# A change to a kernel

A Trainium2 kernel in raw Bass. Each change is traced through the code before it is run; then its result is given, and at the end why.

## The inputs

From the reference program:

~~~python
D_MODEL = 1024
BATCH = 1
SEQ = 256
DEPTH = 2
N_HEADS = 8
N_KV_HEADS = 2
HEAD_DIM = 64
ATTN_WIDTH = N_HEADS * HEAD_DIM
KV_WIDTH = N_KV_HEADS * HEAD_DIM
WINDOW = 128
ROT_DIM = HEAD_DIM // 4
ROPE_THETA = 500000.0
HGRN_HEADS = 4
HGRN_HEAD_DIM = 128
HGRN_WIDTH = HGRN_HEADS * HGRN_HEAD_DIM
CHUNK = 64
NORM_EPS = 1e-6
MASK_VALUE = -1e30
SPLITS = (ATTN_WIDTH, KV_WIDTH, KV_WIDTH, ATTN_WIDTH,
          HGRN_WIDTH, HGRN_WIDTH, HGRN_WIDTH, HGRN_WIDTH,
          D_MODEL, D_MODEL)
IN_WIDTH = 2 * ATTN_WIDTH + 2 * KV_WIDTH + 4 * HGRN_WIDTH + 2 * D_MODEL
DEPTH_2 = 1
N_ATT_HEADS = 8
ATT_WIDTH = N_ATT_HEADS * HEAD_DIM
Q_BLOCK = 128
CONV_WIDTH = 512
CONV_K = 3
N_GROUPS = 4
EXPERTS_PER_GROUP = 4
N_EXPERTS = N_GROUPS * EXPERTS_PER_GROUP
TOP_K_IN_GROUP = 2
D_EXPERT = 256
PLE_DIM = 256
EPS = 1e-6
NEG_INF = -1e30
PROJ_SIZES = (ATT_WIDTH, ATT_WIDTH, ATT_WIDTH, N_ATT_HEADS,
              CONV_WIDTH, CONV_WIDTH, CONV_WIDTH, D_MODEL, D_MODEL)
def setup_inputs(seed=0):
    out = dict(first_inputs(seed))
    for name, value in second_inputs(seed + 1).items():
        if name != "x":
            out[name + "_2"] = value
    return out
def setup_inputs(seed=0):
    import zlib
    import numpy as np
    out = dict(_drawn_inputs(seed))
    spreads = {}
    factors = {'attn_sinks': 8.0,
     'lb_logits': 6.515,
     'q_norm_g_2': 3.968,
     'k_norm_g_2': 4.785,
     'b_rg_2': 3.176,
     'b_re_2': 21.435,
     'ple_norm_g_2': 6.364}
    for name, (base, spread) in spreads.items():
        noise = np.random.default_rng([zlib.crc32(name.encode()), seed]).standard_normal(out[name].shape)
        drawn = base * np.exp(spread * noise) if base else spread * noise
        out[name] = __import__('jax').numpy.asarray(drawn.astype(out[name].dtype))
    for name, factor in factors.items():
        out[name] = (out[name] * factor).astype(out[name].dtype)
    return out
~~~

## The kernel

This version passes the check below. Parts that the changes do not touch are left out, as marked.

~~~python
from contextlib import ExitStack
import numpy as np
import concourse.bass as bass
from concourse import mybir
F32 = mybir.dt.float32
F32R = mybir.dt.float32r
I32 = mybir.dt.int32
U8 = mybir.dt.uint8
ALU = mybir.AluOpType
ACT = mybir.ActivationFunctionType
AX = mybir.AxisListType.X
P = 128
TT = 2
D = 1024
HEAD = 64
KT = D // P
W = 512
RING = 3
# ... lines 19 to 32 left out
NT1 = len(B1_TILES)
# ... lines 34 to 42 left out
T2 = 2 * NT1
TM = T2 + NT2
# ... lines 45 to 74 left out
        self.first = first
        n = len(names)
        self.per = [(n + (p == first)) // 2 for p in range(2)]
    def turn(self, name, layer=0):
        i = self.names.index(name)
        pair = (self.first + i) % 2
        return pair, layer * self.per[pair] + self.base[pair] + i // 2 + 1
# ... lines 82 to 90 left out
AUX1 = Turns(JOBS1, [0, 1], 1)
AUX2 = Turns(JOBS2, [AUX1.base[p] + 2 * AUX1.per[p] for p in range(2)], 1)
# ... lines 93 to 105 left out
def build(nc, A, out):
    ctx = ExitStack()
    with ctx:
# ... lines 109 to 129 left out
        a_tok = sb("a_tok", [P, TT, W])
        v_sb = sb("v_sb", [P, TT, P])
        vh = sb("vh", [P, TT, W])
        qTh = sb("qTh", [P, 1024])
# ... lines 134 to 153 left out
        gain = sb("gain", [P, KT])
# ... lines 155 to 218 left out
        k2 = kTh
# ... lines 220 to 248 left out
        by_size, minus_at, order, before = part(582, 4), part(586, 4), part(590, 4), part(594, 4)
# ... lines 250 to 255 left out
        mm = [ctx.enter_context(nc.psum_tensor(f"mm{i}", [P, 1024], F32)) for i in range(2)]
        aux = [ctx.enter_context(nc.psum_tensor(f"aux{i}", [P, 1024], F32)) for i in range(2)]
        raw_loaded = [sem(f"raw_loaded{i}") for i in range(RING + 1)]
        hi_split, lo_split, tile_done = sem("hi_split"), sem("lo_split"), sem("tile_done")
# ... lines 260 to 267 left out
        names = ("ident_ready", "iota_ready", "amask_ready", "cols_ready", "setup_pe", "lb_in", "lb_exp",
# ... lines 269 to 277 left out
                 "ffn_gain_in", "iota_done", "consts_ready", "ghot_ready", "rank_ready", "order_ready", "at_ready", "order_chain", "pick_ready", "slot_diag_ready",
# ... lines 279 to 285 stand in the diff
        def tile_width(tile):
# ... lines 287 to 296 left out
        def load_rows(engine, some, loaded):
            for name, src in some:
                a = COL_AT[name]
                dst = colrows[a:a + COL_COUNT[name], :]
                if src.shape[1] < P:
                    dst = dst.rearrange("r (two c) -> r two c", two=2)
                    src = src.unsqueeze(1).broadcast_to([1, 2, HEAD])
                engine.dma_start(dst, src).then_inc(loaded, 16)
# ... lines 305 to 310 left out
        def _(sp):
            def load(t, halves, sofar):
# ... lines 313 to 320 stand in the diff
                sp.dma_start(*second).then_inc(raw_loaded[slot(t)], 16)
            def halves(t, tile, layer=None):
                matrix, k0, nk, col, width = tile
                w = A[matrix] if layer is None else A[matrix][layer]
                src = w[k0 * P:(k0 + nk) * P, col:col + width].rearrange("(k p) n -> p k n", p=P)
                dst = raws[slot(t)][:, 0:nk * width].rearrange("p (k n) -> p k n", n=width)
                return [(dst[:, 0:nk // 2], src[:, 0:nk // 2]), (dst[:, nk // 2:nk], src[:, nk // 2:nk])]
            def load_late(t, halves_):
                if slot_before(t) is not None:
                    sp.wait_ge(lo_split, RING + slot_before(t) + 1)
                else:
                    sp.wait_ge(S["router_ready"], 1)
                for dst, src in halves_:
                    sp.dma_start(dst, src).then_inc(raw_loaded[slot(t)], 16)
            def expert_halves(t, e, part):
                if part == "down":
                    src = A["w_down_2"][e].rearrange("(p k) n -> p (k n)", k=2)
# ... lines 338 to 349 left out
            for h in range(2):
                sp.dma_start(f_bias[64 * h:64 * h + 8, :], A["b_f_2"].unsqueeze(1)).then_inc(S["f_bias_in"], 16)
            for a, n, src in ((8, 4, A["b_rg_2"]), (12, 16, A["b_re_2"])):
                sp.dma_start(bias[:, a:a + n], src.partition_broadcast(P)).then_inc(in_small, 16)
            sp.dma_start(wf[:], A["w_in_2"][:, 1536:1544].rearrange("(k p) n -> p k n", p=P)).then_inc(in_small, 16)
            sp.dma_start(wr[:, :, 0:4], A["w_rg_2"].rearrange("(k p) n -> p k n", p=P)).then_inc(in_small, 16)
            sp.dma_start(wr[:, :, 4:20], A["w_re_2"].rearrange("(k p) n -> p k n", p=P)).then_inc(in_small, 16)
            for i in range(NT2):
                load(T2 + i, halves(T2 + i, B2_TILES[i]), T2 + i)
                if i == 0:
                    sp.wait_ge(hT_lo_ready, 4 * KT)
                    sp.dma_start(fw, A["final_norm_w"].partition_broadcast(P)).then_inc(in_fw, 16)
                if i == 1:
                    sp.wait_ge(S["b_ready"], 2)
                    sp.dma_start(p_tok, A["p_2"].rearrange("(t p) n -> p t n", p=P)).then_inc(in_p, 16)
            src = A["w_ple_2"].rearrange("(k p) n -> p k n", p=P)
            dst = raws[slot(TM)].rearrange("p (k n) -> p k n", n=D)
            load_late(TM, [(dst[:, k], src[:, k]) for k in range(2)])
            sp.wait_ge(S["order_ready"], 1)
            first = []
            for key in EXPERT_TILES:
# ... lines 371 to 376 left out
                if t == TM + 1:
                    sp.wait_ge(lo_split, RING + slot_before(t) + 1)
                    for k in range(4):
                        for dst, src in pieces:
                            c = slice(k * 256, (k + 1) * 256)
                            sp.dma_start(dst[:, c], src[:, c]).then_inc(S["first_loaded%d" % k], 16)
                    sp.sem_inc(raw_loaded[slot(t)], 32)
# ... lines 384 to 387 left out
            for c in range(2):
                for tt in range(TT):
                    sp.wait_ge(S["final_ready"], 2 * c + tt + 1)
                    sp.dma_start(out[tt * P:(tt + 1) * P, c * W:(c + 1) * W], x[:, tt, c * W:(c + 1) * W]
                                 ).then_inc(S["out_done"], 16)
            sp.wait_ge(S["out_done"], 64)
        @block.gpsimd
        def _(pool):
            angle_count = [0]
            def step(ins):
                angle_count[0] += 1
                ins.then_inc(S["angle_chain"], 1)
                pool.wait_ge(S["angle_chain"], angle_count[0])
# ... lines 401 to 456 left out
            pool.affine_select(out=sel3, in_=sel3, compare_op=ALU.not_equal, fill=-1.0, base=-64,
                               pattern=[[-1, 8], [0, P]], channel_multiplier=1).then_inc(S["selneg_ready"], 1)
            pool.affine_select(out=tri[:, 0:P], in_=tri[:, 0:P], compare_op=ALU.is_ge, fill=0.0, base=0,
                               pattern=[[1, P]], channel_multiplier=-1).then_inc(S["tri_ready"], 1)
# ... lines 461 to 473 left out
        def _(pe):
# ... lines 475 to 486 left out
            def use_tile(t, sofar, body, n, width=2048, first_half=None):
                if first_half is None:
                    pe.wait_ge(lo_split, sofar + (RING + 1))
                body(tile_parts(t, n, width)).then_inc(tile_done, 1)
# ... lines 491 to 495 left out
            def first_products(dst, w, acts, acts_wait, first_half):
                pe.wait_ge(S["half_hi"], first_half)
# ... lines 498 to 504 left out
                pe.wait_ge(S["half_lo"], first_half)
# ... lines 506 to 509 left out
            def group_T(tiles, first, sofar, acts, turn, acts_wait=None, between=None, mid=None, first_half=None):
                pair, value = turn
                pe.wait_ge(mm_free[pair], value)
                for j in range(len(tiles)):
                    def body(parts):
                        for k in range(4):
                            if first_half is not None and j == 0 and k == 2:
# ... lines 517 to 522 stand in the diff
                                continue
                            if acts_wait is not None:
                                acts_wait(j * 4 + k)
                            for c in range(4):
                                last = products_T(mm[pair][:, c * 256:(c + 1) * 256], parts, k, c,
# ... lines 528 to 534 stand in the diff
                pair, value = turn
                banks, free = (aux, aux_free) if in_aux else (mm, mm_free)
                n_tiles = len(tiles)
                for j, tile in enumerate(tiles):
                    nk, n = tile[2], tile[4]
                    if j == 0:
# ... lines 541 to 550 stand in the diff
                                lhs_wait(j * 4 + k)
                            for tt in range(TT):
                                last = products(banks[pair][:, tt * W:tt * W + n], lhs, j * 4 + k, tt,
# ... lines 554 to 560 stand in the diff
                pair, value = turn
                pe.wait_ge(aux_free[pair], value)
# ... lines 563 to 574 left out
            def spread_r(turn, n):
                pe.wait_ge(S["diag_ready"], n)
                ps = begin(turn)
                for tt in range(TT):
                    last = pe.matmul(ps[:, tt * P:(tt + 1) * P], ones[:], diag[:, tt, :], start=True, stop=True)
                end(turn, last)
# ... lines 581 to 624 left out
            with pe.Fori(0, 2) as L:
                def job(name):
                    return AUX1.turn(name, L)
                def level(j):
                    name = f"L{j}"
                    pe.wait_ge(S["W_ready"], level_count(j, L))
                    ps = begin(job(name))
                    e = E[j % 2 == 0] if j != "pair" else None
                    if j == 8:
                        for h in range(4):
                            last = pe.matmul(ps[:, h * P:(h + 1) * P], e[:, h * 256:h * 256 + P],
                                             e[:, h * 256 + P:h * 256 + 256], start=True, stop=True)
                    else:
                        a, b = (fT, logf) if j == "pair" else (e, e)
                        for i in range(8):
                            last = pe.matmul(ps[:, i * P:(i + 1) * P], a[:, i * P:(i + 1) * P], b[:, i * P:(i + 1) * P],
                                             start=True, stop=True)
                    end(job(name), last)
# ... lines 643 to 671 left out
                def b_transposes():
                    pe.wait_ge(S["b_ready"], L + 1)
                    transposes(job("BT"), [b_tok[:, tt * W + c * P:tt * W + (c + 1) * P] for c in range(4) for tt in range(TT)])
                def a_transposes():
                    pe.wait_ge(S["a_ready"], L + 1)
                    transposes(job("AT"), [a_tok[:, tt, c * P:(c + 1) * P] for c in range(4) for tt in range(TT)])
                def col_transposes():
# ... lines 679 to 685 stand in the diff
                         14: [lambda: pvs(0), lambda: scores(2)],
                         15: [lambda: p_transposes(job("P1"), 1, L), lambda: level(7)],
                         16: [lambda: pvs(1), lambda: level(8)],
                         17: [lambda: p_transposes(job("P2"), 2, L), hgrn_out],
                         18: [lambda: pvs(2)], 19: [b_transposes], 20: [a_transposes],
                         28: [lambda: x_transposes(job("N0"), 0, L * 2 + 3)]}
                def between_from(first):
                    def between(j):
                        for f in after.get(first + j, ()):
# ... lines 695 to 697 left out
                for i, name in enumerate(GROUPS1[:11]):
                    form = group_T if name in ("fh", "qh", "ga0", "ga1", "gb0", "gb1") else group
# ... lines 700 to 706 stand in the diff
                for i, name in enumerate(("a0", "a1", "b0", "b1")):
# ... lines 708 to 711 left out
                    group_T(B1_TILES[t:t + 1], t, L * NT1 + t, aT if i < 2 else bT, MM1.turn(name, L))
                    t += 1
                for i, name in enumerate(("o0", "o1")):
                    group(B1_TILES[t:t + 2], t, L * NT1 + t, hT, AUX1.turn("O0", L) if i == 0 else MM1.turn(name, L),
                          hT_part(L * 2 + 1) if i == 0 else None, between_from(t), in_aux=i == 0)
                    if i == 0:
                        pe.sem_inc(aux_ready[AUX1.turn("O0")[0]], 1)
                    t += 2
            def job(name):
                return AUX2.turn(name)
# ... lines 722 to 735 left out
            def scores2(u):
                if u == 0:
# ... lines 738 to 740 left out
                    pe.wait_ge(S["selneg_ready"], 1)
# ... lines 742 to 754 left out
            after = {1: [forget_logits], 3: [lambda: spread_r(job("RB"), 3)], 4: [q2_transposes],
# ... lines 756 to 761 left out
            def between_from(first):
                def between(j):
                    for f in after.get(first + j, ()):
# ... lines 765 to 767 left out
            for i, name in enumerate(GROUPS2[:10]):
# ... lines 769 to 775 stand in the diff
                    pe.wait_ge(S["bT_lo_ready"], 3)
                if i == 2:
                    pe.wait_ge(S["aT_lo_ready"], 3)
                group_T(B2_TILES[t:t + 1], T2 + t, T2 + t, bT if i < 2 else aT, MM2.turn(name), between=between_from(t))
                t += 1
            for i, name in enumerate(("o0", "o1")):
                group(B2_TILES[t:t + 2], T2 + t, T2 + t, hT, MM2.turn(name), hT_part(5) if i == 0 else None,
# ... lines 783 to 813 left out
            pe.wait_ge(lo_split, TM + RING + 1)
# ... lines 815 to 846 left out
            def up(s, part):
                t = AT_TILE["up%d" % part, s]
                if s > 0:
                    pe.wait_ge(lo_split, t + RING + 1)
# ... lines 851 to 856 left out
                for k in range(4):
                    if s == 0:
                        pe.wait_ge(hT_lo_ready, 6 * KT + 4 * part + k + 1)
                        if k < 3:
                            pe.wait_ge(S["quarter_lo"], 3 * part + k + 1)
                        else:
                            pe.wait_ge(lo_split, t + RING + 1)
# ... lines 864 to 882 left out
            def down(s):
                t = AT_TILE["down", s]
                pe.wait_ge(lo_split, t + RING + 1)
# ... lines 886 to 925 left out
            for c in range(2):
                bank = aux[0] if c == 0 else mm[0]
                for j in range(2):
                    t = TG + 2 * c + j
                    def body(parts):
# ... lines 931 to 947 left out
        def _(act):
# ... lines 949 to 961 left out
            def hi(t, width, sofar, loads):
# ... lines 963 to 970 stand in the diff
                act.activation(w_hi[:, slot(t), 1024:2048], raw[:, slot(t), 1024:2048], ACT.Copy).then_inc(hi_split, 1)
            def squares(h, halves):
                if halves is not None:
# ... lines 974 to 985 left out
            def split_T(turn, h, gains, use):
                pair, value = turn
                act.wait_ge(aux_ready[pair], value)
                for k in range(4):
                    act.activation(hT_hi[:, 4 * h + k, :], aux[pair][:, k * 256:(k + 1) * 256], ACT.Copy,
                                   scale=gains[:, 4 * h + k:4 * h + k + 1]).then_inc(hT_hi_ready, 1)
            def exps(u, n, n_heads):
                act.wait_ge(S["S_ready"], n * 3 + (u + 1))
                w = 1024 // n_heads
                for i in range(n_heads):
                    src = s_ring[:, u % 2, i * w:(i + 1) * w]
# ... lines 997 to 1006 left out
            act.wait_ge(S["gain_now"], 1)
# ... lines 1008 to 1025 stand in the diff
                    act.activation(hst[:, 0:8], hst[:, 8:16], ACT.Exp).then_inc(S["lb_exp"], 1)
                squares(1, L * 2 + 2)
                root()
                def sigmoids():
                    act.wait_ge(S["layer_cols"], L + 1)
# ... lines 1031 to 1036 stand in the diff
                                             bias=lcols[:, h:h + 1])
                    ins.then_inc(S["log_ready"], 1)
                def mm_out(name, dst, event, func=ACT.Copy):
                    pair, value = MM1.turn(name, L)
                    act.wait_ge(S["r_ready"], L + 1)
                    act.wait_ge(tile_done, L * NT1 + (LAST1[name] + RING + 1))
# ... lines 1043 to 1045 left out
                def qh_silu():
                    act.wait_ge(S["qh_scaled"], L + 1)
                    act.activation(qTh[:], qTh[:], ACT.Silu).then_inc(S["qTh_ready"], 1)
# ... lines 1049 to 1051 left out
                def pair_exp():
# ... lines 1053 to 1066 left out
                def q_out():
                    pair, value = MM1.turn("q", L)
                    act.wait_ge(tile_done, L * NT1 + (LAST1["q"] + RING + 1))
# ... lines 1070 to 1092 left out
                def a_split():
                    pair, value = AUX1.turn("AT", L)
                    act.wait_ge(aux_ready[pair], value)
                    act.activation(aT_hi[:, :, :].rearrange("p a b -> p (a b)"), aux[pair][:, :], ACT.Copy
                                   ).then_inc(S["aT_hi_ready"], 1)
# ... lines 1098 to 1104 stand in the diff
                    10: [q_out, lambda: level_exp(5)],
# ... lines 1106 to 1120 left out
                    29: [lambda: act.wait_ge(S["gain_now"], L + 2), lambda: split_T(AUX1.turn("N0", L), 0, gain, L * 2 + 2),
                         lambda: squares(0, L * 2 + 3)],
                }
                for i in range(1, NT1):
                    layer_hi(i + 2)
                    if i == 6:
                        with act.If(L < 1):
                            act.wait_ge(S["rope_in"], 1)
                            act.activation(rope[:, :, :, :].rearrange("p a b c -> p (a b c)"),
                                           rope_t[:, 4:6, :, :].rearrange("p a b c -> p (a b c)"), ACT.Sin
# ... lines 1131 to 1136 stand in the diff
                hi(t, 2048, t, 32 * (t // RING + 1))
# ... lines 1138 to 1144 stand in the diff
            def second_root():
# ... lines 1146 to 1163 left out
            def head_norm(i, name):
                pair, value = MM2.turn(name)
                act.wait_ge(tile_done, LAST2[name] + RING + 1)
                act.wait_ge(S["r_ready"], 4)
                for tt in range(TT):
                    ins = act.activation(E[0][:, tt * W:(tt + 1) * W], mm[pair][:, tt * W:(tt + 1) * W], ACT.Square,
                                         scale=r[:, tt:tt + 1])
                ins.then_inc(S["qsq_ready"], 1)
                act.wait_ge(S["qss_ready"], i + 1)
                act.activation(st[:, 24:40], st[:, 8:24], ACT.Sqrt, bias=one[:, 0:1], scale=1.0 / 64
                               ).then_inc(S["qstd_ready"], 1)
# ... lines 1175 to 1234 left out
            for c in range(2):
                if c == 0:
                    act.wait_ge(S["ple_done"], 1)
                else:
                    act.wait_ge(tile_done, TM + RING + 1)
# ... lines 1240 to 1246 left out
            def high_quarter(t, k):
                ins = act.activation(quarter(his[slot(t)], k), quarter(raws[slot(t)], k), ACT.Copy)
                ins.then_inc(S["quarter_hi"] if k < 3 else hi_split, 1)
            for h in range(2):
                if h == 1:
                    act.wait_ge(tile_done, RING + slot_before(TM + 1) + 1)
# ... lines 1253 to 1259 left out
            act.wait_ge(raw_loaded[slot(TM + 2)], 32 * loads_of(TM + 2))
            act.wait_ge(tile_done, RING + slot_before(TM + 2) + 1)
# ... lines 1262 to 1266 left out
            def silu(s):
                act.wait_ge(tile_done, RING + AT_TILE["up1", s] + 1)
                for w in WINDOWS[s % 4]:
                    src = aux[0][:, w * W:w * W + 256] if s % 4 == 0 else aux[s % 2][:, 0:256]
# ... lines 1271 to 1277 left out
            def eT_high(s):
                act.wait_ge(S["eT_ready"], s + 1)
                dst, src = eT_part(bT_hi if s % 2 else aT_hi, s)
                act.activation(dst, src, ACT.Copy).then_inc(S["eT_hi_ready"], 1)
# ... lines 1282 to 1298 left out
            for h in range(2):
                squares(h, 9 + h)
                act.wait_ge(S["tail_T_ready"], h + 1)
                src = aux[1] if h == 0 else mm[1]
# ... lines 1303 to 1308 left out
            for c in range(2):
                for tt in range(TT):
# ... lines 1311 to 1314 left out
                    act.activation(pg[:, tt, c * W:(c + 1) * W], (aux[0] if c == 0 else mm[0])[:, tt * W:(tt + 1) * W],
                                   ACT.Sigmoid, scale=r[:, tt:tt + 1]).then_inc(S["pg_ready"], 1)
        @block.vector
        def _(dve):
# ... lines 1319 to 1337 left out
            def hold(ins):
                setup_count[0] += 1
                ins.then_inc(S["setup_chain"], 1)
                dve.wait_ge(S["setup_chain"], setup_count[0])
# ... lines 1342 to 1355 left out
            dve.sem_inc(lo_split, RING)
            def low(t, width, sofar):
# ... lines 1358 to 1367 stand in the diff
            link(dve.memset(one[:, 0:1], EPS))
# ... lines 1369 to 1387 left out
            def take_rB(turn):
                pair, value = turn
                dve.wait_ge(aux_ready[pair], value)
                ins = dve.tensor_copy(rB[:], aux[pair][:, 0:TT * P])
                release(ins, aux_free[pair], value)
# ... lines 1393 to 1400 left out
            def rest_T(turn, h, gains, use):
                pair, value = turn
                dve.wait_ge(aux_ready[pair], value)
                for k in range(4):
                    kk = 4 * h + k
                    if k % 2 == 0:
                        dve.wait_ge(hT_hi_ready, use * KT + (kk + 2))
                    dve.scalar_tensor_tensor(out=hT_lo[:, kk, :], in0=aux[pair][:, k * 256:(k + 1) * 256],
                                             scalar=gains[:, kk:kk + 1], in1=hT_hi[:, kk, :].bitcast(F32),
                                             op0=ALU.mult, op1=ALU.subtract).then_inc(hT_lo_ready, 1)
                dve.wait_ge(hT_lo_ready, use * KT + (4 * h + 4))
                dve.sem_inc(aux_free[pair], 1)
# ... lines 1413 to 1417 left out
            def softmax_in(u, n, turn, sinks):
# ... lines 1419 to 1425 left out
                src = aux[pair][:, :].rearrange("p (h k) -> p h k", h=nh)
# ... lines 1427 to 1470 left out
            def add_x(turn, done, c, banks=mm, free=mm_free):
                pair, value = turn
                dve.wait_ge(tile_done, done)
                cs = slice(c * W, (c + 1) * W)
# ... lines 1475 to 1485 stand in the diff
                dve.sem_inc(S["cols_ready"], 1)
# ... lines 1487 to 1514 left out
            dve.sem_clear(S["dve_chain"])
# ... lines 1516 to 1526 stand in the diff
                compute_r(L)
# ... lines 1528 to 1533 left out
                def by_feature_out(name, dst, event=None):
                    scaled(dst, MM1.turn(name, L), L * NT1 + (LAST1[name] + RING + 1), event)
                def f_clamp():
                    take_rB(AUX1.turn("RB", L))
# ... lines 1538 to 1549 stand in the diff
                        ins = dve.tensor_tensor_scan(pre[:, c], segment[:], logf[:, c], 0.0, ALU.mult, ALU.add)
                    link(ins)
                def pair_diffs():
# ... lines 1553 to 1557 left out
                def pair_factors():
# ... lines 1559 to 1561 left out
                    tt_(logf, logf, qTh[:, :], ALU.mult).then_inc(S["W_ready"], 1)
# ... lines 1563 to 1586 left out
                def level_factors(j):
# ... lines 1588 to 1593 left out
                    tt_(half(e, 1), half(e, 1), half(qTh[:, :], 1), ALU.mult).then_inc(S["W_ready"], 1)
                def take_level(j):
                    pair, value = AUX1.turn(f"L{j}", L)
                    dve.wait_ge(aux_ready[pair], value)
                    dve.sem_inc(S["level_seen"], 1)
# ... lines 1599 to 1615 left out
                def k_rope():
                    pair, value = MM1.turn("kv", L)
                    dve.wait_ge(tile_done, L * NT1 + (LAST1["kv"] + RING + 1))
# ... lines 1619 to 1659 left out
                def unit_in(u):
                    softmax_in(u, L, AUX1.turn(f"S{u}", L), sinks)
                def unit_out(u):
                    softmax_out(u, L, AUX1.turn(f"V{u}", L), sinks, z)
                def next_gain():
                    link(dve.tensor_copy(gain[:].unsqueeze(1), gains_all[:, bass.ds(L + 1, 1), :]))
                    dve.sem_inc(S["gain_now"], 1)
# ... lines 1667 to 1673 stand in the diff
                    9: [lambda: take_level(3), lambda: level_factors(4)],
# ... lines 1675 to 1678 left out
                    16: [lambda: take_level(7), lambda: level_factors(8),
                         lambda: by_feature_out("ga0", by_feature(ga, 0), S["gate_in"])],
# ... lines 1681 to 1694 left out
                for i in range(1, NT1 + 1):
                    for f in steps.get(i, ()):
                        f()
                    if i < NT1:
                        layer_low(i + 2)
# ... lines 1700 to 1708 stand in the diff
            low(T2 + 2, 2048, T2 + 2)
# ... lines 1710 to 1715 left out
            def second_r():
# ... lines 1717 to 1721 left out
            def by_feature_out(name, dst, event=None):
                scaled(dst, MM2.turn(name), LAST2[name] + RING + 1, event)
            def forget_gate():
# ... lines 1725 to 1732 left out
            def forget_sums():
# ... lines 1734 to 1737 left out
            def head_norm(i, name, dst):
                pair, value = MM2.turn(name)
                dve.wait_ge(S["qsq_ready"], i + 1)
                link(dve.tensor_reduce(st[:, 8:24], E[0].rearrange("p (a b) -> p a b", b=64), AX, ALU.add))
                dve.sem_inc(S["qss_ready"], 1)
                dve.wait_ge(S["qstd_ready"], i + 1)
                link(dve.reciprocal(st[:, 40:56], st[:, 24:40]))
                for tt in range(TT):
                    c = slice(40 + 8 * tt, 48 + 8 * tt)
                    ins = ts_(st[:, c], st[:, c], r[:, tt:tt + 1], ALU.mult)
                link(ins)
                for tt in range(TT):
                    for a in range(2):
                        c = tt * W + a * 256
                        ins = tt_(dst[:, tt * W:(tt + 1) * W].rearrange("p (j g d) -> p g j d", g=2, d=64)[:, a],
                                  mm[pair][:, c:c + 256].rearrange("p (j d) -> p j d", d=64),
                                  st[:, 40 + 8 * tt + 4 * a:44 + 8 * tt + 4 * a].unsqueeze(2).broadcast_to([P, 4, 64]), ALU.mult)
                release(ins, mm_free[pair], value, S["q2_ready"])
# ... lines 1756 to 1791 left out
            def unit_in(u):
                softmax_in(u, 2, AUX2.turn(f"S{u}"), None)
            def unit_out(u):
                softmax_out(u, 2, AUX2.turn(f"V{u}"), None, None)
# ... lines 1796 to 1803 stand in the diff
                14: [lambda: unit_out(2), lambda: by_feature_out("ga0", by_feature(ga, 0), S["gate_in"])],
                16: [lambda: by_feature_out("ga1", by_feature(ga, 1), S["gate_in"]),
                     lambda: a_rest(aT_lo[:, :, :], aT_hi[:, :, :], "AT", 1024, 3, S["aT_lo_ready"])],
                18: [lambda: by_feature_out("gb0", by_feature(gb, 0), S["gate_in"])],
                20: [lambda: by_feature_out("gb1", by_feature(gb, 1), S["gate_in"])],
# ... lines 1809 to 1840 left out
            steps[25] = [constants]
# ... lines 1842 to 1848 stand in the diff
                tt_(los[slot(t)], raws[slot(t)], his[slot(t)].bitcast(F32), ALU.subtract).then_inc(lo_split, 1)
# ... lines 1850 to 1939 left out
            def low_quarter(t, k):
                if k < 3:
                    dve.wait_ge(S["quarter_hi"], 3 * (t - TM - 1) + k + 1)
                else:
                    dve.wait_ge(hi_split, t + RING + 1)
                tt_(quarter(los[slot(t)], k), quarter(raws[slot(t)], k), quarter(his[slot(t)], k).bitcast(F32), ALU.subtract
                    ).then_inc(S["quarter_lo"] if k < 3 else lo_split, 1)
# ... lines 1947 to 1962 left out
            def hidden(s):
                dve.wait_ge(S["sil_ready"], s + 1)
                for w in WINDOWS[s % 4]:
                    src = aux[0][:, w * W + 256:(w + 1) * W] if s % 4 == 0 else aux[s % 2][:, 256:W]
# ... lines 1967 to 1977 left out
            def eT_rest(s):
                dve.wait_ge(S["eT_hi_ready"], s + 1)
                lo_, hi_ = (bT_lo, bT_hi) if s % 2 else (aT_lo, aT_hi)
                dst, src = eT_part(lo_, s)
                tt_(dst, src, eT_part(hi_, s)[0].bitcast(F32), ALU.subtract).then_inc(S["eT_lo_ready"], 1)
# ... lines 1983 to 2006 left out
            for h in range(2):
                dve.wait_ge(S["tail_T_ready"], h + 1)
                src = aux[1] if h == 0 else mm[1]
# ... lines 2010 to 2017 left out
            for c in range(2):
                for tt in range(TT):
                    dve.wait_ge(S["pg_ready"], 2 * c + tt + 1)
                    cs = slice(c * W, (c + 1) * W)
                    link(tt_(pg[:, tt, cs], pg[:, tt, cs], pl[:, tt, cs], ALU.mult))
                    tt_(x[:, tt, cs], x[:, tt, cs], pg[:, tt, cs], ALU.add).then_inc(S["final_ready"], 1)
# ... lines 2024 to 2041 left out
~~~

## The check

Each version is built for the chip and then run in the instruction-level simulator with its race detector on. The run must end, and the outputs must be finite and agree with the reference within bounds. A version can fail by a data race, a semaphore race, a deadlock, NaN or inf, wrong values, a read of memory that it has not written, or a refusal by the build. The simulator fills memory that was never written with NaN and refuses most reads of bytes that still belong to an earlier tile.

## Change 1, to the kernel above

~~~diff
--- before.py
+++ after.py
@@ -279,7 +279,7 @@
                  "weights_ready", "slots_ready", "slots_taken", "gather_ready", "ple_done", "ple_taken",
                  "sil_ready", "hid_ready", "eT_ready", "eT_hi_ready", "eT_lo_ready", "y_hi_ready", "y_lo_ready",
                  "scatter_ready", "tail_T_ready", "pg_half",
-                 "pg_ready", "final_ready", "out_done", "selneg_ready", "tri_ready", "setup_chain", "angle_chain", "level_seen", "load_begun", "first_loaded0", "first_loaded1", "first_loaded2", "first_loaded3", "quarter_hi", "quarter_lo", "half_loaded", "half_hi", "half_lo",
+                 "pg_ready", "final_ready", "out_done", "selneg_ready", "tri_ready", "setup_chain", "angle_chain", "level_seen", "load_begun", "first_loaded0", "first_loaded1", "first_loaded2", "first_loaded3", "quarter_hi", "quarter_lo", "half_loaded0", "half_loaded1", "half_hi", "half_lo",
                  "dve_chain", "act_chain", "pool_chain")
         S = {n: sem(n) for n in names}
         block = ctx.enter_context(nc.Block())
@@ -313,8 +313,8 @@
                 sp.wait_ge(lo_split, sofar + 1)
                 sp.sem_inc(S["load_begun"], 1)
                 (dst, src), second = halves
-                if t % NT1 == 0:
-                    sp.dma_start(dst, src).then_inc(S["half_loaded"], 16)
+                if t % NT1 in (0, 1):
+                    sp.dma_start(dst, src).then_inc(S["half_loaded%d" % (t % NT1)], 16)
                     sp.sem_inc(raw_loaded[slot(t)], 16)
                 else:
                     sp.dma_start(dst, src).then_inc(raw_loaded[slot(t)], 16)
@@ -517,6 +517,10 @@
                                 pe.wait_ge(lo_split, sofar + (RING + 1))
                             if mid is not None and j == 0 and k == 2:
                                 mid()
+                            if first_half is not None and j == 1 and k == 0:
+                                pe.wait_ge(S["half_lo"], first_half + 1)
+                            if first_half is not None and j == 1 and k == 2:
+                                pe.wait_ge(lo_split, sofar + (RING + 2))
                             if first_half is not None and j == 0 and k < 2:
                                 if k == 0:
                                     first_products(mm[pair], parts, acts, acts_wait, first_half)
@@ -528,7 +532,7 @@
                                                   [a[:, j * 4:j * 4 + 4] for a in acts],
                                                   j == 0 and k == 0 and c % 2 == 0, j == len(tiles) - 1 and k == 3)
                         return last
-                    use_tile(first + j, sofar + j, body, W, first_half=first_half if j == 0 else None)
+                    use_tile(first + j, sofar + j, body, W, first_half=first_half)
                     if between is not None:
                         between(j)
             def group(tiles, first, sofar, lhs, turn, lhs_wait=None, between=None, mid=None, in_aux=False, first_half=None):
@@ -541,10 +545,10 @@
                         pe.wait_ge(free[pair], value)
                     def body(parts):
                         for k in range(nk):
-                            if first_half is not None and j == 0 and k == 0:
-                                pe.wait_ge(S["half_lo"], first_half)
-                            if first_half is not None and j == 0 and k == 2:
-                                pe.wait_ge(lo_split, sofar + (RING + 1))
+                            if first_half is not None and k == 0:
+                                pe.wait_ge(S["half_lo"], first_half + j)
+                            if first_half is not None and k == 2:
+                                pe.wait_ge(lo_split, sofar + (RING + 1 + j))
                             if mid is not None and j == 0 and k == 2:
                                 mid()
                             if lhs_wait is not None:
@@ -554,7 +558,7 @@
                                                 [q[:, k, :] for q in parts], j == 0 and k == 0,
                                                 j == n_tiles - 1 and k == nk - 1)
                         return last
-                    use_tile(first + j, sofar + j, body, n, nk * n, first_half if j == 0 else None)
+                    use_tile(first + j, sofar + j, body, n, nk * n, first_half)
                     if between is not None:
                         between(j)
             def begin(turn):
@@ -679,7 +683,7 @@
                     with pe.If(L < 1):
                         pe.wait_ge(in_rows, 16 * 9)
                         pe.transpose(mm[1][:, W:W + N_COLS], colrows, ident[0:N_COLS, 0:N_COLS]).then_inc(S["setup_pe"], 1)
-                after = {0: [col_transposes], 1: [lambda: spread_r(job("RB"), L + 1)], 5: [lambda: level("pair")], 7: [lambda: level(2)], 8: [lambda: level(3)],
+                after = {0: [col_transposes], 1: [lambda: spread_r(job("RB"), L + 1)], 6: [lambda: level("pair")], 7: [lambda: level(2)], 8: [lambda: level(3)],
                          9: [lambda: level(4)], 10: [q_transposes, k_transposes],
                          11: [lambda: scores(0), lambda: level(5)], 12: [lambda: scores(1)],
                          13: [lambda: p_transposes(job("P0"), 0, L), lambda: level(6)],
@@ -700,7 +704,7 @@
                     form(B1_TILES[t:t + 2], t, L * NT1 + t, hT, MM1.turn(name, L),
                          hT_part(L * 2) if i == 0 else None, between_from(t),
                          (lambda: x_transposes(job("N1"), 1, L * 2 + 2)) if i == 0 else None,
-                         first_half=L + 1 if i == 0 else None)
+                         first_half=L * 2 + 1 if i == 0 else None)
                     if i == 0:
                         pe.wait_ge(S["cols_ready"], 1)
                     t += 2
@@ -769,7 +773,7 @@
                 form = group if name in ("q", "k", "v") else group_T
                 form(B2_TILES[t:t + 2], T2 + t, T2 + t, hT, MM2.turn(name), hT_part(4) if i == 0 else None,
                      between_from(t), (lambda: x_transposes(job("N1"), 1, 6)) if i == 0 else None,
-                     first_half=3 if i == 0 else None)
+                     first_half=5 if i == 0 else None)
                 t += 2
             for i, name in enumerate(("b0", "b1", "a0", "a1")):
                 if i == 0:
@@ -963,8 +967,8 @@
                 act.wait_ge(raw_loaded[slot(t)], loads)
                 act.wait_ge(tile_done, sofar + 1)
                 act.activation(w_hi[:, slot(t), 0:width], raw[:, slot(t), 0:width], ACT.Copy).then_inc(hi_split, 1)
-            def hi_in_halves(t, sofar, loads, n):
-                act.wait_ge(S["half_loaded"], n * 16 + 16)
+            def hi_in_halves(t, sofar, loads, stage):
+                act.wait_ge(S["half_loaded%d" % (t % NT1)], stage * 16 + 16)
                 act.wait_ge(tile_done, sofar + 1)
                 act.activation(w_hi[:, slot(t), 0:1024], raw[:, slot(t), 0:1024], ACT.Copy).then_inc(S["half_hi"], 1)
                 act.wait_ge(raw_loaded[slot(t)], loads)
@@ -1008,18 +1012,18 @@
             split_T((1, 1), 0, gain, 0)
             hi_in_halves(0, 0, 32, 0)
             squares(0, None)
-            hi(1, 2048, 1, 32)
+            hi_in_halves(1, 1, 32, 0)
+            split_T(AUX1.turn("N1"), 1, gain, 0)
             act.sem_clear(S["act_chain"])
             with act.Fori(0, 2) as L:
                 def per(i):
                     return L * (32 * NT1 // RING) + 32 * (i // RING + 1)
                 def layer_hi(i):
-                    if i == NT1:
+                    if i >= NT1:
                         hi_in_halves(i, L * NT1 + i, per(i), L + 1)
                     else:
                         hi(i, tile_width(B1_TILES[i]) if i < NT1 else 2048, L * NT1 + i, per(i))
                 chain[0] = 0
-                split_T(AUX1.turn("N1", L), 1, gain, L * 2)
                 layer_hi(2)
                 with act.If(L < 1):
                     act.wait_ge(S["lb_in"], 1)
@@ -1031,6 +1035,7 @@
                     act.wait_ge(S["fT_ready"], L + 1)
                     link(act.activation(E[0], fT, ACT.Sigmoid))
                     act.activation(kTh[:], fT, ACT.Sigmoid, scale=-1.0).then_inc(S["sig_ready"], 1)
+                def logarithms():
                     for h in range(4):
                         c = slice(h * 256, (h + 1) * 256)
                         ins = act.activation(logf[:, c], E[0][:, c], ACT.Ln, scale=lcols[:, 4 + h:5 + h],
@@ -1098,7 +1103,7 @@
                 def T_out(dst, name, width, event, **kw):
                     copy_out(dst, AUX1.turn(name, L), width, event, **kw)
                 steps = {
-                    2: [sigmoids], 4: [pair_exp, qh_silu],
+                    2: [sigmoids], 3: [logarithms], 4: [pair_exp, qh_silu],
                     6: [lambda: level_exp(2), lambda: mm_out("vh", vh, S["vh_ready"])],
                     7: [lambda: level_exp(3)],
                     8: [kv_out, lambda: level_exp(4)],
@@ -1131,6 +1136,7 @@
                                            ).then_inc(S["rope_sin"], 1)
                     for f in steps.get(i, ()):
                         f()
+                split_T(AUX1.turn("N1", L + 1), 1, gain, L * 2 + 2)
                 act.sem_clear(S["act_chain"])
             chain[0] = 0
             def hi2(t):
@@ -1138,7 +1144,6 @@
             act.wait_ge(in_small, 16 * 5)
             act.wait_ge(S["wf_zero"], 1)
             act.activation(by_half(wf_hi), wf_twice, ACT.Copy).then_inc(S["wf_hi_ready"], 1)
-            split_T(AUX2.turn("N1"), 1, gain, 4)
             hi2(T2 + 2)
             squares(1, 6)
             root()
@@ -1358,10 +1363,11 @@
                 dve.wait_ge(hi_split, sofar + RING + 1)
                 tt_(w_lo[:, slot(t), 0:width], raw[:, slot(t), 0:width], w_hi[:, slot(t), 0:width].bitcast(F32), ALU.subtract
                     ).then_inc(lo_split, 1)
-            def low_in_halves(t, sofar, n):
+            def low_first_half(t, n):
                 dve.wait_ge(S["half_hi"], n + 1)
                 tt_(w_lo[:, slot(t), 0:1024], raw[:, slot(t), 0:1024], w_hi[:, slot(t), 0:1024].bitcast(F32), ALU.subtract
                     ).then_inc(S["half_lo"], 1)
+            def low_second_half(t, sofar):
                 dve.wait_ge(hi_split, sofar + RING + 1)
                 tt_(w_lo[:, slot(t), 1024:2048], raw[:, slot(t), 1024:2048], w_hi[:, slot(t), 1024:2048].bitcast(F32), ALU.subtract
                     ).then_inc(lo_split, 1)
@@ -1475,11 +1481,14 @@
                 ins = tt_(x[:, :, cs], x[:, :, cs], banks[pair][:, :].rearrange("p (t n) -> p t n", t=TT), ALU.add)
                 release(ins, free[pair], value)
             rest_T((1, 1), 0, gain, 0)
-            low_in_halves(0, 0, 0)
+            low_first_half(0, 0)
+            low_second_half(0, 0)
             for h in range(2):
                 dve.wait_ge(in_x[h], 16)
                 dve.sem_inc(x_ready, 1)
-            low(1, 2048, 1)
+            low_first_half(1, 1)
+            rest_T(AUX1.turn("N1"), 1, gain, 0)
+            low_second_half(1, 1)
             def take_cols():
                 dve.wait_ge(S["setup_pe"], 2)
                 hold(dve.tensor_copy(cols[:], mm[1][:, W:W + N_COLS]))
@@ -1516,11 +1525,11 @@
             with dve.Fori(0, 2) as L:
                 chain[0] = 0
                 def layer_low(i):
-                    if i == NT1:
-                        low_in_halves(i, L * NT1 + i, L + 1)
+                    if i >= NT1:
+                        low_first_half(i, L * 2 + (i - NT1 + 2))
+                        low_second_half(i, L * NT1 + i)
                     else:
                         low(i, tile_width(B1_TILES[i]) if i < NT1 else 2048, L * NT1 + i)
-                rest_T(AUX1.turn("N1", L), 1, gain, L * 2)
                 with dve.If(L < 1):
                     take_cols()
                 layer_low(2)
@@ -1538,12 +1547,13 @@
                     by_feature_out("fh", fT)
                     link(ts_(fT, fT, GATE_FLOOR, ALU.max))
                     dve.sem_inc(S["fT_ready"], 1)
-                def scan():
+                def key_gate():
                     dve.wait_ge(S["sig_ready"], L + 1)
                     for h in range(4):
                         c = slice(h * 256, (h + 1) * 256)
                         ins = ts_(kTh[:, c], kTh[:, c], lcols[:, 4 + h:5 + h], ALU.mult)
                     ins.then_inc(S["kTh_ready"], 1)
+                def scan():
                     dve.wait_ge(S["log_ready"], L + 1)
                     for h in range(4):
                         c = slice(h * 256, (h + 1) * 256)
@@ -1667,7 +1677,7 @@
                 def merged(name, gate, c, other=None):
                     merge(MM1.turn(name, L), L * NT1 + (LAST1[name] + RING + 1), gate, c, other, L * 2 + 1)
                 steps = {
-                    2: [f_clamp], 3: [scan, pair_diffs], 4: [lambda: by_feature_out("qh", qTh[:], S["qh_scaled"])],
+                    2: [f_clamp], 3: [key_gate], 4: [scan, pair_diffs, lambda: by_feature_out("qh", qTh[:], S["qh_scaled"])],
                     5: [pair_factors, lambda: level_diffs(2)],
                     6: [lambda: take_level("pair"), lambda: level_factors(2), lambda: level_diffs(3)],
                     8: [lambda: take_level(2), lambda: level_factors(3), k_rope, lambda: level_diffs(4)],
@@ -1700,9 +1710,9 @@
                     if i == 9:
                         with dve.If(L < 1):
                             later_gains()
+                rest_T(AUX1.turn("N1", L + 1), 1, gain, L * 2 + 2)
                 dve.sem_clear(S["dve_chain"])
             chain[0] = 0
-            rest_T(AUX2.turn("N1"), 1, gain, 4)
             dve.wait_ge(S["wf_hi_ready"], 1)
             tt_(by_half(wf_lo), wf_twice, by_half(wf_hi).bitcast(F32), ALU.subtract).then_inc(S["wf_lo_ready"], 1)
             compute_r(2)
@@ -1796,8 +1806,8 @@
             def merged(name, gate, c, other=None):
                 merge(MM2.turn(name), LAST2[name] + RING + 1, gate, c, other, 5)
             steps = {
-                1: [second_r], 2: [lambda: head_norm(0, "q", a_tok[:, :, :].rearrange("p a b -> p (a b)"))],
-                4: [lambda: take_rB(AUX2.turn("RB")), forget_gate, lambda: head_norm(1, "k", k2[:, :])], 5: [forget_sums],
+                1: [lambda: low(T2 + 3, 2048, T2 + 3), second_r], 2: [lambda: head_norm(0, "q", a_tok[:, :, :].rearrange("p a b -> p (a b)"))],
+                4: [lambda: take_rB(AUX2.turn("RB")), forget_gate, lambda: low(T2 + 6, 2048, T2 + 6), lambda: head_norm(1, "k", k2[:, :])], 5: [forget_sums],
                 7: [lambda: unit_in(0)], 8: [lambda: unit_in(1), lambda: by_feature_out("cc", E[1])],
                 10: [lambda: unit_out(0), lambda: unit_in(2), make_u],
                 11: [conv], 12: [lambda: unit_out(1)], 13: [conv_gate],
@@ -1842,7 +1852,7 @@
             for i in range(1, NT2 + 1):
                 for f in steps.get(i, ()):
                     f()
-                if T2 + i + 2 <= TM:
+                if T2 + i + 2 <= TM and i not in (1, 4):
                     low(T2 + i + 2, 2048, T2 + i + 2)
             def split_low(t):
                 dve.wait_ge(hi_split, t + RING + 1)
~~~

### Trace

1. Hunks, in order.
- Semaphore `half_loaded` becomes `half_loaded0` and `half_loaded1`.
- SP `load` sends the first half of tiles 0 and 1 of each stage to its own semaphore, plus a `sem_inc` of 16 on `raw_loaded`.
- PE `group_T`, `group` and `use_tile` give tile j=1 half waits on `half_lo` and `lo_split`.
- PE `level("pair")` moves from after tile 5 to after tile 6. `first_half` becomes L*2+1, and 5 in the second block.
- ACT `hi_in_halves` takes a stage and is used for tile 1. `split_T` of N1 moves before the loop and to the loop end. `logarithms` is split from `sigmoids`, at step 3. The `split_T` after the loop goes.
- DVE `low_in_halves` becomes two functions, and `rest_T` of N1 moves likewise. `scan` is split into `key_gate` (step 3) and `scan` (step 4). `low(T2+3)` and `low(T2+6)` move inside steps 1 and 4.

2. Constants. There are 11 printed groups of two tiles, then four single tiles, then two groups of two: 22+4+4 gives NT1=30. The second block has 20+4+4, so NT2=28, T2=60, TM=88. `t % NT1 in (0, 1)` selects 0, 1 and then 60, 61. The last `load` of the second block is tile 87, below 90, so no extra hit. The loop call is not printed; its slots need Python indices 0..29.

3. Does `half_loaded1` meet its waits? Tile 1 of stages 0, 1, 2 brings 16, 32, 48. ACT waits `stage * 16 + 16`, with stage 0 before the loop and L+1 for i=31: 16, 32, 48. 31 % 30 = 1 picks the right name. Within one semaphore, the next load waits on `lo_split`, which follows ACT's read. Two DMAs in flight do not share it, the hazard the Trainium skill describes in its DMA page on the semaphore count of 16.

4. `raw_loaded` for tile 31: per(31)=L*320+32*11=352 at L=0. Slot 1 holds tiles 1, 4, ..., 31, eleven tiles. Each still adds 16 by `sem_inc` and 16 by the second DMA. The total is unchanged.

5. `half_hi` and `half_lo` counts. ACT increments for tiles 0, 1, 30, 31, 60, 61: values 1 to 6. DVE `low_first_half(0, 0)` waits 1 and `(1, 1)` waits 2. In the loop n = L*2+(i-NT1+2) waits 3, 4 at L=0 and 5, 6 at L=1. PE uses first_half 1, 3 and 5, and one more for j=1. All agree.

6. Does PE read a half not yet split? Columns 0:1024 hold k=0,1 of width 512, and k=2 waits `lo_split` at sofar+RING+2, which is tile sofar+1. In `group` the form is RING+1+j, the same value. `half_lo` follows DVE's wait on `half_hi`, so the high half is covered. Overwriting slot 1 is held by `act.wait_ge(tile_done, sofar + 1)`, still in `hi_in_halves`; for tile 31 that is 32, with RING in the initial count, meaning tile 28 is done.

7. Start-up deadlock? DVE does `low_second_half(0, 0)`, `x_ready` twice, `low_first_half(1, 1)`, `rest_T`. PE does tile 0 k=0,1, waits for tile 0's low part, then runs `mid()`, the N1 transposes. ACT has finished tile 1's halves and reaches `split_T`. `rest_T` gets `hT_hi_ready`, PE proceeds to j=1, then waits at k=2 for `low_second_half(1, 1)`, which DVE issues next. `take_cols` comes later and PE waits `cols_ready` only after the group. DVE's lines 1487 to 1514 now follow `rest_T`; they are left out, so whether PE needs one of them for N1 is not visible.

8. `AUX1.turn("N1", L + 1)` at L=1 gives layer 2. AUX2's base is `AUX1.base[p] + 2 * AUX1.per[p]`, and both start with first=1. N1 is issued in tile 0's `mid`, before any printed aux job, so its index is 0 in both, on the program order: pair 1, value 2*per[1]+base[1]+1 in either naming. The use numbers are 0, 2, 4, the old `L * 2` and 4.

9. Loop-end order. ACT at i=29 has issued tile 31 and the N0 split; `split_T` then waits for PE in the next layer. Each engine runs its own loop. PE needs tile 30's low part (DVE i=28), x half 1 (the DVE steps up to 30) and the aux bank released after O0; all precede DVE's `rest_T`. `split_T` and `rest_T` show no `link`, so the chain clears after them matter not. After L=1, ACT's copy into `wf_hi` now follows `split_T`; PE needs wf at `forget_logits`, after tile 1. That makes no cycle. Gain is the copy made by `next_gain`, as for N0.

10. `logarithms` reads E[0], written at step 2 under `link`, with `layer_hi(5)` between. Can DVE overwrite E[0], fT or logf meanwhile? `key_gate` touches kTh only, after `sig_ready`; `scan` waits `log_ready` before `pair_diffs`. ACT's i=3 needs tile 2 done, supplied by low parts already issued. `pair_diffs` still precedes the qh output into qTh.

11. `level("pair")` after tile 6: PE needs tile 6's low part (DVE i=4) and the bank released by qh (DVE step 4). `W_ready` comes at step 5. DVE step 6 `take_level("pair")` waits for PE, which needs nothing from step 6 first. `level(2)` follows after tile 7, so the aux order holds.

12. Second block. DVE i=1: `low(T2+3)` waits `hi_split` of tile 63; i=4: `low(T2+6)` waits tile 66. The filter `i not in (1, 4)` removes exactly the duplicates, so `lo_split` counts stay in order. ACT's hi for tile 66 needs tile 63 done, whose low part came at i=1. RB is consumed before it. ACT's own loop is left out: if its hi comes first in each trip, as in the layer loop, neither wait closes a cycle.

13. One more semaphore is allocated; the list is partly left out and the total cannot be formed. L+1 and L*2+2 are the same kind of loop expressions already in use.

14. Weighing: no printed line gives a fault. The riskiest new access is PE's early read of tile 1's first half, closed by `pe.wait_ge(S["half_lo"], first_half + 1)`. What remains is the unseen start-up lines and the ACT order in the second block. The forecast is a pass.

Verdict before the run: it passes the check (chance of passing: 83 in 100).

### Result

The version passed the check. It also gave the right result on a Trainium2 chip.

## Why change 1 passed

A near version failed with a semaphore race:

~~~text
SemaphoreRace: Activation (I-5228) waits for semaphore $236 half_loaded >= 16, which can be met by SP (I-88) (incremented it to 16) and also by SP (I-108) (incremented it to 32): on hardware the wait may pass after either.
~~~

From that version to this one:

~~~diff
--- before.py
+++ after.py
@@ -280,5 +280,5 @@
                  "sil_ready", "hid_ready", "eT_ready", "eT_hi_ready", "eT_lo_ready", "y_hi_ready", "y_lo_ready",
                  "scatter_ready", "tail_T_ready", "pg_half",
-                 "pg_ready", "final_ready", "out_done", "selneg_ready", "tri_ready", "setup_chain", "angle_chain", "level_seen", "load_begun", "first_loaded0", "first_loaded1", "first_loaded2", "first_loaded3", "quarter_hi", "quarter_lo", "half_loaded", "half_hi", "half_lo",
+                 "pg_ready", "final_ready", "out_done", "selneg_ready", "tri_ready", "setup_chain", "angle_chain", "level_seen", "load_begun", "first_loaded0", "first_loaded1", "first_loaded2", "first_loaded3", "quarter_hi", "quarter_lo", "half_loaded0", "half_loaded1", "half_hi", "half_lo",
                  "dve_chain", "act_chain", "pool_chain")
         S = {n: sem(n) for n in names}
@@ -315,5 +315,5 @@
                 (dst, src), second = halves
                 if t % NT1 in (0, 1):
-                    sp.dma_start(dst, src).then_inc(S["half_loaded"], 16)
+                    sp.dma_start(dst, src).then_inc(S["half_loaded%d" % (t % NT1)], 16)
                     sp.sem_inc(raw_loaded[slot(t)], 16)
                 else:
@@ -968,6 +968,6 @@
                 act.wait_ge(tile_done, sofar + 1)
                 act.activation(w_hi[:, slot(t), 0:width], raw[:, slot(t), 0:width], ACT.Copy).then_inc(hi_split, 1)
-            def hi_in_halves(t, sofar, loads, n):
-                act.wait_ge(S["half_loaded"], n * 16 + 16)
+            def hi_in_halves(t, sofar, loads, stage):
+                act.wait_ge(S["half_loaded%d" % (t % NT1)], stage * 16 + 16)
                 act.wait_ge(tile_done, sofar + 1)
                 act.activation(w_hi[:, slot(t), 0:1024], raw[:, slot(t), 0:1024], ACT.Copy).then_inc(S["half_hi"], 1)
@@ -1013,5 +1013,5 @@
             hi_in_halves(0, 0, 32, 0)
             squares(0, None)
-            hi_in_halves(1, 1, 32, 1)
+            hi_in_halves(1, 1, 32, 0)
             split_T(AUX1.turn("N1"), 1, gain, 0)
             act.sem_clear(S["act_chain"])
@@ -1021,5 +1021,5 @@
                 def layer_hi(i):
                     if i >= NT1:
-                        hi_in_halves(i, L * NT1 + i, per(i), L * 2 + (i - NT1 + 2))
+                        hi_in_halves(i, L * NT1 + i, per(i), L + 1)
                     else:
                         hi(i, tile_width(B1_TILES[i]) if i < NT1 else 2048, L * NT1 + i, per(i))
~~~

The easiest place to break was the start. `sp.wait_ge(lo_split, sofar + 1)` lets tiles 0 and 1 load together, because DVE adds RING = 3 to `lo_split` beforehand. Both first-half DMAs can therefore be in flight at once.

In the near version both incremented `half_loaded` by 16. The message says that Activation (I-5228), waiting for 16, could be satisfied by SP (I-88) or SP (I-108). These are likely the first halves of tiles 0 and 1. ACT could then read tile 0's raw half before it landed. The Trainium skill's DMA page gives the rule: DMAs finish independently, and two in flight on one semaphore can fill each other's count. The message reports the same ambiguity.

Here `S["half_loaded%d" % (t % NT1)]` gives each tile its own semaphore. With NT1 = 30, tiles 0, 30, 60 use one and tiles 1, 31, 61 the other, each reaching 16, 32, 48. The waits `stage * 16 + 16`, with stages 0 and then L + 1, match. Within one semaphore, tile 31's load needs `lo_split` 32, so tiles 0 to 28 are split and ACT's wait for tile 1 has long passed.

The simulator and the chip both passed this version. The near version on a chip: not run.

The trace in hindsight. The forecast was right. Step 3 decided it: one semaphore per tile position, values 16, 32, 48, and a new load only after the earlier tile's low split. Its statement that two DMAs in flight do not share the semaphore is exactly what separates the two versions. Step 14 named PE's early read as the riskiest access instead; step 5's count closes that too.

One sentence of step 4 is false as written: of the eleven tiles in slot 1 only tiles 1 and 31 add 16 by `sem_inc`; the other nine take the `else` branch, where both DMAs add 16 to `raw_loaded`. Each tile still adds 32, so the step's total stands.

Step 7 left open the lines between `take_cols` and the loop. Step 8 inferred N1's index in unprinted job lists. Step 11 relied on an unprinted group order for the bank that qh frees. Step 12 assumed ACT's unprinted order. The pass settles these for the simulator's checks, and the chip result shows that its run finished correctly.

To carry over. When a second DMA is moved onto a semaphore that a first one already increments, check whether both can be in flight at once before a wait that counts only the first; if so, equal-sized increments cannot tell which data landed, and each needs its own semaphore unless the second's increment is ordered after that wait or after the first's increment.
